# A change to a kernel

A Trainium2 kernel in raw Bass. Each change is traced through the code before it is run; then its result is given, and at the end why.

## The inputs

From the reference program:

~~~python
D_MODEL = 1024
BATCH = 1
SEQ = 256
DEPTH = 2
N_MIXERS = 2
Q_BLOCK = 128
ROPE_THETA = 10000.0
NORM_EPS = 1e-6
DIFF_HEAD_DIM = 64
DIFF_HEADS = D_MODEL // (2 * DIFF_HEAD_DIM)
DIFF_QK_WIDTH = DIFF_HEADS * 2 * DIFF_HEAD_DIM
DIFF_V_DIM = 2 * DIFF_HEAD_DIM
DIFF_V_WIDTH = DIFF_HEADS * DIFF_V_DIM
MLA_NOPE = 128
MLA_ROPE = 64
MLA_QK_DIM = MLA_NOPE + MLA_ROPE
MLA_V = 128
MLA_HEADS = D_MODEL // MLA_V
MLA_Q_LORA = 3 * D_MODEL // 8
MLA_KV_LORA = D_MODEL // 4
MLA_A_WIDTH = MLA_Q_LORA + MLA_KV_LORA + MLA_ROPE
N_GROUPS = 8
EXPERTS_PER_GROUP = 8
N_EXPERTS = N_GROUPS * EXPERTS_PER_GROUP
TOP_K = 2
EXPERT_FF = D_MODEL // 4
DEPTH_2 = 1
HEAD_DIM = 64
N_HEADS_SWA = D_MODEL // (2 * HEAD_DIM)
N_KV_SWA = max(1, N_HEADS_SWA // 4)
N_HEADS_FOX = D_MODEL // (2 * HEAD_DIM)
WINDOW = 128
BLOCK = 128
D_FF = ((8 * D_MODEL // 3 + 127) // 128) * 128
CONV_WIDTH = 3
EPS = 1e-6
NEG = -1e30
Q_A = N_HEADS_SWA * HEAD_DIM
KV_A = N_KV_SWA * HEAD_DIM
F_B = N_HEADS_FOX
def setup_inputs(seed=0):
    out = dict(first_inputs(seed))
    for name, value in second_inputs(seed + 1).items():
        if name != "x":
            out[name + "_2"] = value
    return out
def setup_inputs(seed=0):
    import zlib
    import numpy as np
    out = dict(_drawn_inputs(seed))
    spreads = {}
    factors = {'diff_lambda_k2': 4.106,
     'mla_q_a_norm': 5.603,
     'mla_kv_a_norm': 2.992,
     'mla_q_norm': 7.694,
     'mla_k_norm': 5.313,
     'moe_b_group': 3.882,
     'moe_b_expert': 3.93,
     'b_ada_2': 3.371,
     'g_attn_2': 7.717,
     'b_f_2': 3.42,
     'sinks_2': 170.309,
     'g_mlp_2': 4.803,
     'conv_b_2': 8.0}
    for name, (base, spread) in spreads.items():
        noise = np.random.default_rng([zlib.crc32(name.encode()), seed]).standard_normal(out[name].shape)
        drawn = base * np.exp(spread * noise) if base else spread * noise
        out[name] = __import__('jax').numpy.asarray(drawn.astype(out[name].dtype))
    for name, factor in factors.items():
        out[name] = (out[name] * factor).astype(out[name].dtype)
    return out
~~~

## The kernel

This version passes the check below. Parts that the changes do not touch are left out, as marked.

~~~python
import math
from contextlib import ExitStack
import numpy as np
import concourse.bass as bass
from concourse import mybir
ALU = mybir.AluOpType
ACT = mybir.ActivationFunctionType
F32 = mybir.dt.float32
I32 = mybir.dt.int32
AX = mybir.AxisListType.X
P = 128
S = 256
TT = S // P
D = 1024
DC = D // P
EPS = 1e-6
NEG = -1e30
FAR = -NEG
NB = 512
# ... lines 20 to 51 left out
def expert_tables():
# ... lines 53 to 57 left out
    def column(x):
        return np.concatenate([x, x])
    cols = [column(x) for x in (1e6 - e, e, least, first_at, 0 * e)]
    cols += [rows[0], rows[1], 0 * p]
    return np.concatenate([np.tile(np.concatenate(rows), (P, 1)), np.stack(cols, 1)], 1)
def shape_constants():
# ... lines 64 to 74 left out
    diagonal, earlier = np.where(k <= q, q - k, FAR), np.where(q + P - k < WINDOW, q + P - k, FAR)
    dist = np.concatenate([diagonal, earlier, diagonal], 1)
    before = (np.arange(P)[:, None] < np.arange(P)[None, :]).astype(np.float32)
    upto = (np.arange(P)[:, None] <= np.arange(P)[None, :]).astype(np.float32)
    parts = [np.eye(P), before, np.ones((P, P)), rope, causal, upto, dist, expert_tables()]
    return np.concatenate([p.astype(np.float32) for p in parts], 1)
KEPT = dict(ident=P, before=P, ones=P, rope=2 * TT * ROT, causal=S)
LATER = dict(upto=P, dist=SPAN, experts=2 * P + 3 * E + 8)
def build(nc, t, out):
    with ExitStack() as ctx:
        def sb(name, shape, dt=F32):
            return ctx.enter_context(nc.sbuf_tensor(name, shape, dt))
# ... lines 87 to 94 left out
        def shared(kind, total):
            if kind not in counted_up:
                counted_up[kind] = [ctx.enter_context(nc.semaphore(kind)), 0]
            signal = Signal(*counted_up[kind])
            counted_up[kind][1] += total
            return signal
        X = sb("X", [P, TT, D])
        hn = sb("hn", [P, TT, D])
# ... lines 103 to 109 left out
        stat = sb("stat", [P, 456])
# ... lines 111 to 115 left out
        ident, ones, before = at["ident"], at["ones"], at["before"]
# ... lines 117 to 139 left out
        modc = stat[:, 384:416].rearrange("p (k c) -> p k c", k=4)
        eb = pT[:, 0:FF].rearrange("p (b n) -> p b n", b=1)
        modrow = sb("modrow", [P, NB])
        order_i = A[:, 7768:7768 + E].bitcast(I32)
        over_i = A[:, 7832:7833].bitcast(I32)
        half = stat[:, 368:384]
        bank = [ctx.enter_context(nc.psum_tensor(f"bank{i}", [P, NB], F32)) for i in range(8)]
        forget_dram = nc.dram_tensor("forget_scratch", (HEADS * S,), F32, kind="Internal").ap()
        mod_dram = nc.dram_tensor("mod_scratch", (6 * D,), F32, kind="Internal").ap()
# ... lines 149 to 155 left out
            def done(self, ins):
                self.n += 1
                ins.then_inc(self.count_sem.sem, 1)
                self.eng.wait_ge(*self.count_sem(self.n))
        dv, po = Steps(dve_step), Steps(pool_step)
# ... lines 161 to 183 left out
        def slot(u):
            s = units[u][2]
            if s < RING:
                return ring[:, s, :]
            s -= RING
            if s > EXTRA:
                return spare_slots[:, s - EXTRA - 1, :]
            if s == EXTRA:
                return X[:, :, :].rearrange("p t d -> p (t d)")
            return BC[:, s * UNIT:(s + 1) * UNIT] if s < IN_BC else A[:, (s - IN_BC) * UNIT:(s - IN_BC + 1) * UNIT]
        def load_unit(sp, u):
            view, src, s, nth, earlier = units[u]
            if earlier is not None:
                sp.wait_ge(*earlier)
            sp.dma_start(view(slot(u)), src).then_inc(unit_full[s].sem, 16)
        def unit_here(pe, u):
# ... lines 200 to 208 stand in the diff
            def square(act, tt):
# ... lines 210 to 220 stand in the diff
                dve.wait_ge(*rooted(tt + 1))
                nc.vector.tensor_scalar(hn[:, tt, :], X[:, tt, :], rstd[:, tt:tt + 1], None,
                                        ALU.mult).then_inc(scaled.sem, 1)
            def turn(pe, tt):
                if late_root:
                    tile_ready(pe, tt)
                else:
                    pe.wait_ge(*scaled(tt + 1))
                rows = X if late_root else hn
                for c in range(DC):
                    i = nc.tensor.transpose(bank[4 + 2 * tt + c // 4][:, (c % 4) * P:(c % 4 + 1) * P],
                                            rows[:, tt, c:D:DC], ident)
                    if c % 4 == 3:
                        i.then_inc(turned.sem, 1)
            def evac(eng, tt, scalar):
                for s, v in extra:
                    eng.wait_ge(*s(v))
                eng.wait_ge(*turned(2 * tt + scalar + 1))
                for k in range(4):
                    c = k + 4 * scalar
                    dst, ps = hT[:, c, tt * P:(tt + 1) * P], bank[4 + 2 * tt + scalar][:, k * P:(k + 1) * P]
                    if scalar:
                        i = nc.scalar.activation(dst, ps, ACT.Identity, scale=gain[:, c:c + 1],
                                                 bias=shift[:, c:c + 1] if shift is not None else 0.0)
                    elif shift is None:
                        i = nc.vector.tensor_scalar(dst, ps, gain[:, c:c + 1], None, ALU.mult)
                    else:
                        i = nc.vector.tensor_scalar(dst, ps, gain[:, c:c + 1], shift[:, c:c + 1], ALU.mult, ALU.add)
                    i.then_inc((out_a if scalar else out_v).sem, 1)
            def column(pe, tt, c):
                pe.wait_ge(*(out_a if c >= 4 else out_v)(4 * tt + c % 4 + 1))
            def tile(pe, tt):
                column(pe, tt, 3)
                column(pe, tt, DC - 1)
# ... lines 255 to 261 stand in the diff
            products.product(pe, 0)
            norm.turn(pe, 0)
            products.product(pe, 1)
        def close_vector(dve, products, norm, first_added=True):
            if not first_added:
                products.add(dve, 0, 0)
            products.add(dve, 0, 1)
            norm.scale(dve, 0)
            products.add(dve, 1, 0)
            norm.evac(dve, 0, 0)
            products.add(dve, 1, 1)
            norm.scale(dve, 1)
            norm.evac(dve, 1, 0)
        def close_scalar(act, norm):
            for tt in range(TT):
                norm.square(act, tt)
                norm.evac(act, tt, 1)
        def close_vector_late(dve, products, norm):
            products.add(dve, 0, 1)
            products.add(dve, 1, 0)
            norm.evac(dve, 0, 0)
            products.add(dve, 1, 1)
            norm.evac(dve, 1, 0)
        def close_vector_halves(dve, products, norm):
            for nb in range(2):
                for tt in range(TT):
                    products.add(dve, tt, nb)
            for tt in range(TT):
                norm.evac(dve, tt, 0)
        def close_vector_ahead(dve, products, norm):
            for nb in range(2):
                for tt in range(TT):
                    products.add(dve, tt, nb)
            for tt in range(TT):
                norm.scale(dve, tt)
# ... lines 297 to 303 stand in the diff
            for tt in range(TT):
                for nb in range(2):
                    products.product(pe, tt, nb)
            keep_warm(pe, 7, NB, warm)
            norm.turn(pe, 0)
        def table_of(function):
            nc.scalar.activation(stat[:, 10:11], half[:, 0:1], function)
        def keep_warm(pe, b, width, times=1):
            for _ in range(times):
                nc.tensor.matmul(bank[b][:, 0:width], ident, konst[:, P:P + width], start=True, stop=True)
        class OutStage:
            def __init__(self, blocks, add_to, heads_norm=None, gain=None, by_channel=False):
                self.blocks, self.add_to, self.heads_norm, self.gain = blocks, add_to, heads_norm, gain
                self.by_channel, turns = by_channel, 0 if by_channel else TT
                self.summed, self.added = shared("block_summed", 2), shared("block_added", 2 * TT)
                self.turned = shared("turn_done", 2 * turns)
                self.out_v, self.out_a = shared("turn_out_v", turns), shared("turn_out_a", turns)
            def channel(self, tt, c):
                return hn[:, tt, c * P:(c + 1) * P] if self.by_channel else hT[:, c, tt * P:(tt + 1) * P]
            def turn_bank(self, tt, g):
                return bank[((2, 3), (5, 7))[tt][g]]
            def turn_heads(self, pe, tt, g, heads_ready):
                heads_ready(pe, tt, g)
                for k in range(4):
                    c = 4 * g + k
                    i = nc.tensor.transpose(self.turn_bank(tt, g)[:, k * P:(k + 1) * P], hn[:, tt, c * P:(c + 1) * P], ident)
                i.then_inc(self.turned.sem, 1)
            def evac_heads(self, eng, tt, g):
# ... lines 332 to 334 left out
                if g == 0 and self.gain is not None:
                    i = nc.scalar.activation(dst, ps, ACT.Identity, scale=self.gain)
                elif g == 0:
                    i = nc.scalar.activation(dst, ps, ACT.Copy)
                elif self.gain is not None:
                    i = nc.vector.tensor_scalar(dst, ps, self.gain, None, ALU.mult)
# ... lines 341 to 348 left out
            def pieces(self, pe, first, last):
                for k in range(first, last):
# ... lines 351 to 356 left out
                    i = nc.tensor.matmul(bank[2 + n][:, :], self.channel(0, c), view(slot(u))[:, c % 4, :], start=(c == 0),
                                         stop=(c == DC - 1))
                    if c == DC - 1:
                        i.then_inc(self.summed.sem, 1)
            def product(self, pe, n):
                for u, view, cn, _ in self.blocks[n][1]:
                    unit_here(pe, u)
                    g = self.blocks[n][1].index((u, view, cn, False))
                    for c in range(4 * g, 4 * g + 4):
                        self.heads_in(pe, 1, c)
                        i = nc.tensor.matmul(bank[n][:, :], self.channel(1, c), view(slot(u))[:, c % 4, :], start=(c == 0),
                                             stop=(c == DC - 1))
                    i.then_inc(unit_done.sem, 1)
            def add(self, dve, tt, n):
                if tt == 0:
                    dve.wait_ge(*self.summed(n + 1))
                else:
                    dve.wait_ge(*done_with(self.blocks[n][1][-1][0]))
                self.add_to(tt, n, bank[2 * (1 - tt) + n][:, :]).then_inc(self.added.sem, 1)
            def ready(self, eng, tt):
                eng.wait_ge(*self.added(2 * (tt + 1)))
# ... lines 378 to 426 left out
        def project_stage(name, ready, lhs, blocks, evac, fold=None, sbanks=(0, 1, 2, 3), turn_next=None, parted=None,
                          column=None, second=None, amid=None):
            st = Stage()
            copied = shared("product_copied", TT * len(blocks))
            def ps(n, tt):
                return bank[sbanks[2 * (n % 2) + tt]]
            def last_unit(n):
                return blocks[n][1][-1][0]
            def tensor(pe):
                for n, (w, parts) in enumerate(blocks):
# ... lines 437 to 440 left out
                    total = sum(p[2] for p in parts)
                    for tiles in ([(0,), (1,)] if n == 0 else [(0, 1)]):
                        if n == 0 and not column:
                            ready(pe, tiles[0])
                        seen = 0
                        for u, view, cn, keep in parts:
                            if amid and n == 1 and seen == parts[0][2]:
# ... lines 448 to 453 left out
                            for tt in tiles:
                                for c in range(cn):
                                    if split and c == cn // 2:
                                        unit_here(pe, u)
                                    if n == 0 and column:
                                        column(pe, tt, seen + c)
# ... lines 460 to 469 left out
            for n, (w, parts) in enumerate(blocks):
                if parts[-1][3]:
# ... lines 472 to 478 left out
            def drain(eng):
                for n, (w, parts) in enumerate(blocks):
# ... lines 481 to 485 left out
            st.tensor, st.drain, st.copied = tensor, drain, copied
            return st
        def square_units(w, ncols, order="(p c)", kc=DC, per=4, col0=0, nb=NB):
            src = w.rearrange("(p c) n -> p c n", c=kc) if order == "(p c)" else w.rearrange("(c p) n -> p c n", p=P)
            blocks = []
            for n0 in range(0, ncols, nb):
                wd = min(nb, ncols - n0)
                parts = []
                for c0 in range(0, kc, per):
# ... lines 495 to 498 left out
                    parts.append((u, view, cn, False))
                blocks.append((wd, parts))
            return blocks
        def turn_stage(name, ready, jobs, by=None, fill_ready=None, banks=(4, 5), signal="turn_done"):
            st = Stage()
# ... lines 504 to 509 left out
            def tensor(pe, first=0, last=len(fills)):
                if first == 0:
                    ready(pe)
                for f in range(first, last):
# ... lines 514 to 517 left out
                    for k, (src, w, dst, scale) in enumerate(fills[f]):
                        for tt in range(TT):
                            i = nc.tensor.transpose(bank[banks[f % len(banks)]][0:w, k * S + tt * P:k * S + (tt + 1) * P],
# ... lines 521 to 542 left out
            def done(eng):
                eng.wait_ge(*out_v(by_scalar.count(False)))
                eng.wait_ge(*out_a(by_scalar.count(True)))
# ... lines 546 to 548 left out
        def attention_stage(name, ready, heads, scale, bias, out, filler=None, mix=False, sink=0, squares=None,
                            turned_in=pT, heads_ready=None, beside=None, scores_first=False,
                            head_turned=None, last_turned=None):
            st = Stage()
# ... lines 553 to 560 left out
            copied, summed, stored = (shared("head_copied", items), shared("head_summed", items),
# ... lines 562 to 570 left out
            def tensor(pe):
# ... lines 572 to 596 left out
                def sum_v(i):
# ... lines 598 to 602 left out
                    if by_channel:
# ... lines 604 to 608 left out
                        x.then_inc(summed.sem, 1)
# ... lines 610 to 615 left out
                    x.then_inc(summed.sem, 1)
# ... lines 617 to 646 left out
            def vector(dve):
                def mask(i):
# ... lines 649 to 651 left out
                    for m in range(maps):
                        over_scale = bias(i, m, dve)
                        dve.wait_ge(*scored(maps * i + m + 1))
                        nc.vector.tensor_tensor_reduce(
                            out=SC[:, i % 3, m, 0:w], in0=scores(i, m)[:, 0:w], in1=over_scale, scale=-scale,
                            scalar=3e38, op0=ALU.add, op1=ALU.min, accum_out=nmax[:, i % 3, m:m + 1]).then_inc(masked.sem, 1)
# ... lines 658 to 683 left out
                def store(i):
                    tt, h, w = place(i)
                    dve.wait_ge(*summed(i + 1))
# ... lines 687 to 717 left out
            def scalar(act):
# ... lines 719 to 730 left out
                def copy(i):
                    tt, h, w = place(i)
                    act.wait_ge(*turned(i + 1))
                    if i >= 3:
                        act.wait_ge(*summed(i - 2))
# ... lines 736 to 756 left out
            def done(eng):
                eng.wait_ge(*stored(items))
# ... lines 759 to 811 left out
        n1 = norm_stage(lambda eng, tt: eng.wait_ge(*x_in[tt](16 * (2 - tt))), gains[:, 0, 0, :], extra=[(first, N_FIRST)],
                        late_root=True)
# ... lines 814 to 841 left out
        def setup_scalar(act):
# ... lines 843 to 845 left out
            nc.scalar.activation(csig, ccol, ACT.Exp, scale=-1.0).then_inc(lam_exp.sem, 1)
# ... lines 847 to 856 left out
        def square_qk(act, n):
            if n >= 4:
                return
            for tt in range(TT):
# ... lines 861 to 864 left out
                nc.scalar.activation(sq1[:, j % 2, :], qk_rows[:, tt, n * NB:(n + 1) * NB], ACT.Square).then_inc(p1_sq.sem, 1)
# ... lines 866 to 876 left out
        def rope_vector(dve):
# ... lines 878 to 893 left out
            nc.vector.tensor_copy(stat[:, 8:9], stat[:, 64:65]).then_inc(p1_qk.sem, 1)
            cond1.vector(dve, DC - 4)
        def rope_gpsimd(pool):
            for j in range(8):
# ... lines 898 to 900 left out
                nc.gpsimd.tensor_tensor(stat[:, b:b + 8], stat[:, 96:104], half[:, 0:8], ALU.pow).then_inc(p1_rs.sem, 1)
# ... lines 902 to 909 left out
        class Conditioning:
# ... lines 911 to 944 left out
            def scalar(self, act):
# ... lines 946 to 948 left out
                nc.scalar.activation(modrow[:, :], self.bank[:, :], ACT.Copy).then_inc(self.copied.sem, 1)
# ... lines 950 to 954 left out
            def ready(self, eng):
# ... lines 956 to 958 left out
        class LastValues:
# ... lines 960 to 965 left out
            def product(self, tt, c):
# ... lines 967 to 981 left out
            def copy(self, act, tt):
# ... lines 983 to 986 left out
                nc.scalar.activation(v_rows[:, tt, NB:D], bank[2][:, :], ACT.Copy,
                                     scale=n1.rstd[:, tt:tt + 1]).then_inc(self.copied.sem, 1)
# ... lines 989 to 1006 left out
        def sub_squares(act, i):
# ... lines 1008 to 1010 left out
            nc.scalar.activation(sub_sq[:, i % 2, :], hn[:, tt, h * P:(h + 1) * P], ACT.Square,
                                 accum_out=stat[:, 64 + i:65 + i]).then_inc(n_sq.sem, 1)
# ... lines 1013 to 1018 left out
        def sub_gpsimd(pool):
            for i in range(TT * HEADS):
                pool.wait_ge(*n_sq(i + 1))
                ss = stat[:, 64 + i:65 + i]
                po.done(nc.gpsimd.tensor_scalar(ss, ss, 1.0 / P, EPS, ALU.mult, ALU.add))
                nc.gpsimd.tensor_tensor(stat[:, 80 + i:81 + i], ss, half[:, 0:1], ALU.pow).then_inc(n_rs.sem, 1)
# ... lines 1025 to 1033 left out
        def moe(layer, name, x_ready, x_free, rows_free, slots_free, early, after_norm=None,
                last_vector=None, spare_first=True):
            st = Stage()
            nrm = norm_stage(x_ready, gains[:, 1, layer, :], late_root=True)
            st.norm = nrm
            gain = gains[:, 1, layer, :]
# ... lines 1040 to 1055 left out
            summed, added = shared("moe_summed", 3), shared("moe_added", 4)
# ... lines 1057 to 1132 left out
            def tensor(pe):
# ... lines 1134 to 1312 left out
                nc.tensor.matmul(HID[:, 0:P], ident, ident, start=True, stop=True).then_inc(summed.sem, 1)
# ... lines 1314 to 1316 left out
            def product(pe, tt, nb):
# ... lines 1318 to 1321 left out
                last_rows(tt, 1).then_inc(summed.sem, 1)
            def add(dve, tt, nb):
                dve.wait_ge(*summed(1 if nb == 0 else tt + 2))
                nc.vector.tensor_copy(X[:, tt, nb * NB:(nb + 1) * NB], bank[2 * tt + nb][:, :]).then_inc(added.sem, 1)
            def vector(dve):
# ... lines 1327 to 1380 left out
                def tokens(b, nth=2):
                    dve.wait_ge(*gathered(2 * b + nth))
                    nc.vector.tensor_tensor(xg[:, 0:4, :], TOKENS[0][:, :].rearrange("p (c n) -> p c n", c=4),
                                            gain[:, 0:4].unsqueeze(2).broadcast_to([P, 4, P]), ALU.mult).then_inc(tokens_v.sem, 1)
# ... lines 1385 to 1445 left out
                def block(b, m, kind, following, i=None):
# ... lines 1447 to 1485 left out
                    nc.vector.tensor_copy(yrow[:, 0:NB], SIDE[0][:, :]).then_inc(rows_v.sem, 1)
# ... lines 1487 to 1492 left out
                with dve.If(over > 0):
# ... lines 1494 to 1513 left out
                    with dve.Fori(0, E) as e:
                        with dve.Fori(0, WINDOWS) as k:
# ... lines 1516 to 1524 left out
                            nc.vector.tensor_tensor(xg[:, :, 0:CAP], SIDE[0][:, :].rearrange("p (c n) -> p c n", c=DC),
                                                    gain.unsqueeze(2).broadcast_to([P, DC, CAP]), ALU.mult).then_inc(f_x.sem, 1)
# ... lines 1527 to 1531 left out
                            nc.vector.tensor_copy(f_rows_at[:, 0:NB], SIDE[0][0:CAP, :])
                            nc.vector.tensor_copy(f_rows_at[:, NB:D], SIDE[1][0:CAP, :]).then_inc(f_rows.sem, 1)
            def scalar(act):
                for tt in range(TT):
                    act.wait_ge(*nrm.rooted(tt + 1))
                    nc.scalar.activation(tokens_by_channel[:, tt, :, :], X[:, tt, :].rearrange("p (j c) -> p c j", c=DC),
                                         ACT.Copy, scale=nrm.rstd[:, tt:tt + 1]).then_inc(hn_ready.sem, 1)
# ... lines 1539 to 1541 left out
                nc.scalar.activation(stat[:, 9:10], half[:, 0:1], ACT.Copy).then_inc(f_down.sem, 1)
                def tokens(b, nth=1):
                    act.wait_ge(*gathered(2 * b + nth))
                    for c in range(4, DC):
                        i = nc.scalar.activation(xg[:, c, :], TOKENS[1][:, (c - 4) * P:(c - 3) * P], ACT.Identity,
                                                 scale=gain[:, c:c + 1])
# ... lines 1548 to 1551 left out
                def block(b, m, kind, following, i=None):
                    act.wait_ge(*(after_ups if following is not None else after_gates)(m, kind))
                    nc.scalar.activation(eb[:, 0, :], GATE[:, 0:FF], ACT.Exp, scale=-1.0).then_inc(exped.sem, 1)
# ... lines 1555 to 1559 left out
                    nc.scalar.activation(yrow[:, NB:D], SIDE[1][:, :], ACT.Copy).then_inc(rows_a.sem, 1)
# ... lines 1561 to 1567 left out
                with act.If(over > 0):
                    with act.Fori(0, E * WINDOWS) as n:
                        act.wait_ge(*f_up(n + 1))
                        nc.scalar.activation(eb[0:CAP, 0, :], GATE[0:CAP, 0:FF], ACT.Exp, scale=-1.0).then_inc(f_exp.sem, 1)
                        act.wait_ge(*f_turned(n + 1))
                        copy_hidden(CAP).then_inc(f_hT.sem, 1)
            def sync(sp):
# ... lines 1575 to 1583 left out
                def load_block(m, kind, numbers, parts=(0, 1, 2), i=None):
                    n = kind.experts
                    for part in parts:
# ... lines 1587 to 1592 left out
                def ordered_block(m, kind, place, i=None, parts=(0, 1, 2)):
                    load_block(m, kind, numbers_of(kind, place, i), parts, i)
                def last_halves(m, place):
# ... lines 1596 to 1598 left out
                    for half in range(2):
                        for q in range(n):
# ... lines 1601 to 1605 left out
                            sp.dma_start(dst[:, :, half * NB:(half + 1) * NB], src[:, :, half * NB:(half + 1) * NB]
# ... lines 1607 to 1659 left out
                if after_norm:
                    after_norm(pool)
                pool.wait_ge(*overflow(1))
                pool.wait_ge(*rows_v(BLOCKS))
                pool.wait_ge(*rows_a(BLOCKS))
                over = pool.value_load(over_i[0:1, 0:1], min_val=0, max_val=S)
                with pool.If(over > 0):
                    with pool.Fori(0, E) as e:
                        pool.wait_ge(*f_down(e * WINDOWS + 1))
                        for k, w in enumerate((gate_w, up_w, down_w)):
                            pool.dma_start(f_weights[:, k * 2048:(k + 1) * 2048],
                                           w[bass.ds(e, 1), :, :].rearrange("e (p c) n -> p (e c n)", p=P)
                                           ).then_inc(f_full.sem, 16)
# ... lines 1673 to 1679 stand in the diff
            return lambda eng: eng.wait_ge(*stage.scored(maps * (item + 1)))
        def a1_left(eng):
            a1.ready(eng)
            eng.wait_ge(*n_sq(TT * HEADS))
        first_half, second_half = scored_by(a1, 2, HEADS + 3), scored_by(a1, 2, 2 * HEADS - 1)
        m1 = moe(0, "m1", o1.ready, a1_left, t1.ready,
                 [(0, t1.ready), (1, t1.ready), (2, first_half), (3, second_half)], 8, spare_first=False)
        m1_units = (m1_base, m1_base + 3 * E)
        n2 = norm_stage(m1.ready, gains[:, 0, 1, :], late_root=True)
        A_WIDTH = MLA_Q + MLA_KV + ROT
        def copy_a(eng, n, tt, ps):
            n2.have_root(eng)
            return nc.scalar.activation(hn[:, tt, n * NB:n * NB + ps.shape[1]], ps, ACT.Copy, scale=n2.rstd[:, tt:tt + 1])
# ... lines 1693 to 1695 left out
        def latent_scalar(act, k):
            a, b = a_parts[k]
            act.wait_ge(*pa.copied(2 * k + 2))
            for tt in range(TT):
                nc.scalar.activation(BC[:, k * 1024 + tt * 512:k * 1024 + tt * 512 + b - a], hn[:, tt, a:b], ACT.Square,
                                     accum_out=stat[:, 64 + 2 * k + tt:65 + 2 * k + tt]).then_inc(a_sq.sem, 1)
        pa = project_stage("pa", n2.tile, hT_lhs, square_units(t["mla_w_a"][0], A_WIDTH), copy_a, latent_scalar,
                           turn_next=lambda pe: n2.turn(pe, 1), column=n2.column, amid=lambda pe: t3.tensor(pe, 0, 2))
        def latent_gpsimd(pool):
            pool.wait_ge(*pe_zeroed(1))
            for k, (a, b) in enumerate(a_parts):
                pool.wait_ge(*a_sq(2 * k + 2))
                r = stat[:, 448 + 2 * k:450 + 2 * k]
                po.done(nc.gpsimd.tensor_scalar(r, stat[:, 64 + 2 * k:66 + 2 * k], 1.0 / (b - a), EPS, ALU.mult, ALU.add))
                nc.gpsimd.tensor_tensor(r, r, half[:, 0:TT], ALU.pow).then_inc(a_rs.sem, 1)
        cT = BC[:, 8192:8192 + 5 * S].rearrange("p (c s) -> p c s", c=5)
        q_turns = [(lambda tt, c=c: hn[:, tt, c:MLA_Q:3], P, cT[:, c, :], mla_gain[:, c:c + 1]) for c in range(3)]
        kv_turns = [(lambda tt, c=c: hn[:, tt, MLA_Q + c:MLA_Q + MLA_KV:2], P, cT[:, 3 + c, :], mla_gain[:, 3 + c:4 + c])
# ... lines 1714 to 1723 left out
        def copy_q(eng, n, tt, ps):
            eng.wait_ge(*a_rs(1))
            return nc.scalar.activation(q_l[:, tt, 2 * n:2 * n + 2, :], ps.rearrange("p (h d) -> p h d", h=2), ACT.Copy,
                                        scale=stat[:, 448 + tt:449 + tt])
        def copy_kv(eng, n, tt, ps):
            kv = ps.rearrange("p (h d) -> p h d", h=2)
            eng.wait_ge(*a_rs(2))
            r = stat[:, 450 + tt:451 + tt]
            nc.scalar.activation(k_l[:, tt, 2 * n:2 * n + 2, 0:NOPE], kv[:, :, 0:NOPE], ACT.Copy, scale=r)
            return nc.scalar.activation(v_l[:, tt, 2 * n:2 * n + 2, :], kv[:, :, NOPE:], ACT.Copy, scale=r)
        pq = project_stage("pq", lambda pe, tt: queries_turned(pe), lambda c, tt: cT[:, c, tt * P:(tt + 1) * P],
                           square_units(t["mla_w_qb"][0], 1536, kc=3, per=3, nb=2 * MLA_QK), copy_q,
# ... lines 1736 to 1739 left out
        for n in range(2):
            u = plan(lambda a: a.rearrange("p (c n) -> p c n", c=2), kv_src[:, :, n * 1024:(n + 1) * 1024])
            for hf in range(2):
                kv_blocks.append((NB, [(u, lambda a, hf=hf: a.rearrange("p (c n) -> p c n", c=2)[:, :, hf * NB:(hf + 1) * NB],
                                        2, hf == 0)]))
        def q_left(pe, tt):
            t3.ready(pe)
# ... lines 1747 to 1754 left out
        l_spare = (hn[:, :, :].rearrange("p t d -> p (t d)"), hT[:, :, :].rearrange("p c s -> p (c s)"))
        def l_squares(j):
            return l_spare[j % 2][:, 0:TT * L_HEADS * MLA_QK].rearrange("p (t h d) -> p t h d", t=TT, h=L_HEADS)
        def l_stat(j, a):
            a += 8 * (j % 2)
            return stat[:, a:a + TT * L_HEADS]
        def heads_scalar(act, j):
# ... lines 1762 to 1766 left out
            nc.scalar.activation(l_squares(j), x, ACT.Square).then_inc(l_sq.sem, 1)
        pkv = project_stage("pkv", q_left, lambda c, tt: cT[:, 3 + c, tt * P:(tt + 1) * P], kv_blocks, copy_kv,
                            lambda act, n: heads_scalar(act, 4 + n), second=last_q_left)
        def heads_gpsimd(pool):
            for j in range(len(l_items)):
                pool.wait_ge(*l_ss(j + 1))
                mean = l_stat(j, 100)
                po.done(nc.gpsimd.tensor_scalar(mean, l_stat(j, 68), 1.0 / MLA_QK, EPS, ALU.mult, ALU.add))
                nc.gpsimd.tensor_tensor(l_stat(j, 84), mean, half[:, 0:TT * L_HEADS], ALU.pow).then_inc(l_rs.sem, 1)
        def heads_vector(dve):
            for tt in range(TT):
                nc.vector.tensor_copy(k_l[:, tt, :, NOPE:], hn[:, tt, MLA_Q + MLA_KV:A_WIDTH].unsqueeze(1)
# ... lines 1779 to 1845 left out
        def rotary_zero_gpsimd(pool):
            m1.ready(pool, 1)
            pool.wait_ge(*n2.rooted(TT))
# ... lines 1849 to 1856 left out
        o2 = OutStage(square_units(t["mla_w_out"][0], D, order="(c p)"), add_x)
# ... lines 1858 to 1860 left out
        def rows_turned(eng):
            t4.ready(eng)
        first_half_2, second_half_2 = scored_by(a2, 1, HEADS + 3), scored_by(a2, 1, 2 * HEADS - 1)
        m2 = moe(1, "m2", o2.ready, a2.ready, rows_turned,
# ... lines 1865 to 1867 left out
        mod_in, mod_ready = sem("mod_in"), sem("mod_ready")
        b_cols = stat[:, 256:288].rearrange("p (k c) -> p k c", k=4)
        MOD = (0, 1, 3, 4)
        def load_columns(pool, k):
            m = MOD[k]
            pool.dma_start(modc[:, k, :], mod_dram[m * D:(m + 1) * D].rearrange("(p c) -> p c", c=DC)
                           ).then_inc(mod_in.sem, 16)
            pool.dma_start(b_cols[:, k, :], t["b_ada_2"][m * D:(m + 1) * D].rearrange("(p c) -> p c", c=DC)
                           ).then_inc(mod_in.sem, 16)
        def conditioning_gpsimd(pool):
            cond1.ready(pool)
            cond2.ready(pool)
            for k in range(3):
                load_columns(pool, k)
        def scale_column(k):
            dv.done(nc.vector.tensor_scalar(modc[:, 2 * k + 1, :], modc[:, 2 * k + 1, :], 1.0, None, ALU.add))
            return nc.vector.tensor_tensor(modc[:, 2 * k + 1, :], modc[:, 2 * k + 1, :], gains2[:, k, :], ALU.mult)
        def conditioning_vector(dve):
            dve.wait_ge(*mod_in(16 * 6))
            dv.done(nc.vector.tensor_tensor(modc[:, 0:3, :], modc[:, 0:3, :], b_cols[:, 0:3, :], ALU.add))
            scale_column(0).then_inc(mod_ready.sem, 1)
            dve.wait_ge(*mod_ready(1))
        def last_column_gpsimd(pool):
            cond3.ready(pool)
            load_columns(pool, 3)
        def last_column_vector(dve):
# ... lines 1894 to 1900 stand in the diff
        def wide_unit(a):
            return a.rearrange("p (c n) -> p c n", c=DC)
        def z_unit(col):
            return plan(wide_unit, in_src[:, :, col:col + 2 * P])
        z_blocks = square_units(t["w_in_2"], 264, col0=VB + 2 * P)
        kv_unit = z_unit(KA)
        z_blocks.append((P, [(kv_unit, lambda a: wide_unit(a)[:, :, P:], DC, True)]))
        z_at = (VB + 2 * P, VA)
# ... lines 1909 to 1915 stand in the diff
        for col, n in zip((QA, QA + 2 * P, QB, QB + 2 * P, KB, KB + 2 * P), (3, 1, 2, 1, 1, 0)):
            cond3.plan(n)
            turned_units.append(z_unit(col))
        class SplitValues:
            def __init__(self):
                self.unit = z_unit(VB)
                self.first, self.copied = shared("head_summed", 1), shared("product_copied", TT)
            def at(self, tt):
                return bank[(0, 3)[tt]][:, 0:2 * P]
            def product(self, tt, c):
                return nc.tensor.matmul(self.at(tt), hT[:, c, tt * P:(tt + 1) * P], wide_unit(slot(self.unit))[:, c, :],
                                        start=(c == 0), stop=(c == DC - 1))
            def first_tile(self, pe):
                unit_here(pe, self.unit)
                z_left(pe, 2)
                for c in range(DC):
                    i = self.product(0, c)
                i.then_inc(self.first.sem, 1)
            def second_tile(self, pe, k):
                for c in (2 * k, 2 * k + 1):
                    i = self.product(1, c)
# ... lines 1937 to 1948 left out
        def channel_bank(f):
            return bank[(2, 3, 0, 1, 2, 3, 2)[f]]
# ... lines 1951 to 2016 left out
        fox = stat[:, 288:288 + 5 * TT * HEADS].rearrange("p (k t h) -> p k t h", k=5, t=TT)
# ... lines 2018 to 2023 left out
        def tables_gpsimd(pool):
            m2.ready(pool, 1)
            pool.wait_ge(*n3.rooted(TT))
            pool.dma_start(upto, later["upto"]).then_inc(table3.sem, 16)
            pool.dma_start(dist, later["dist"]).then_inc(table3.sem, 16)
        def forget_vector(dve):
# ... lines 2030 to 2044 left out
            nc.vector.tensor_scalar(f_sum, bank[7][:, 0:TT * HEADS].rearrange("p (t h) -> p t h", t=TT), ROT ** 0.5, None,
# ... lines 2046 to 2048 left out
            nc.vector.tensor_copy(fT, bank[7][0:HEADS, 0:S]).then_inc(fx_rows.sem, 1)
            channels_evac(dve, 4)
        def forget_scalar(act):
            act.wait_ge(*fx(1))
            nc.scalar.activation(f_abs, f_abs, ACT.Exp, scale=-1.0).then_inc(fx_exp.sem, 1)
            act.wait_ge(*fx(2))
            nc.scalar.activation(f_abs, f_abs, ACT.Ln).then_inc(fx_log.sem, 1)
        def forget_sums(pe):
            pe.wait_ge(*table3(32))
            pe.wait_ge(*fx_ready(1))
            nc.tensor.matmul(bank[7][:, 0:HEADS], upto, f_log[:, 0, :], start=True, stop=True)
            nc.tensor.matmul(bank[7][:, HEADS:2 * HEADS], ones, f_log[:, 0, :], start=True, stop=False)
            nc.tensor.matmul(bank[7][:, HEADS:2 * HEADS], upto, f_log[:, 1, :], start=False,
                             stop=True).then_inc(fx_sum.sem, 1)
        def forget_turn(pe):
            pe.wait_ge(*fx_col(1))
            for tt in range(TT):
                i = nc.tensor.transpose(bank[7][0:HEADS, tt * P:(tt + 1) * P], f_sum[:, tt, :], ident)
# ... lines 2067 to 2090 left out
        def bias_gpsimd(pool):
            pool.wait_ge(*table3(32))
            for i in range(TT * HEADS):
# ... lines 2094 to 2098 left out
                for m in range(2):
# ... lines 2100 to 2106 left out
                    po.done(nc.gpsimd.tensor_scalar(b, fk[:, head, 0:P * (tt + 1)], -1.0, f_sum[:, tt, head:head + 1],
# ... lines 2108 to 2114 left out
        gate_rows = [BC[:, 6144:6144 + D], A[:, 5632:5632 + D]]
        gate_bias = [BC[:, 7168:7168 + D], BC[:, 6144:6144 + D]]
        scratch = [(pT[:, 0:NB], A[:, 7568:7568 + NB]), (BC[:, 7168:7168 + NB], BC[:, 7680:7680 + NB])]
        g_fin = A[:, 0:D]
        fin_in = sem("fin_in")
        def gate_gpsimd(pool, k):
            m = (2, 5)[k]
            pool.dma_start(gate_rows[k], mod_dram[m * D:(m + 1) * D].partition_broadcast(P)).then_inc(gate_in[k].sem, 16)
            pool.dma_start(gate_bias[k], t["b_ada_2"][m * D:(m + 1) * D].partition_broadcast(P)).then_inc(gate_in[k].sem, 16)
# ... lines 2124 to 2126 left out
        def gated(k):
            def add(tt, n, ps):
                xs = X[:, tt, n * NB:(n + 1) * NB]
                product = scratch[k][n]
                dv.done(nc.vector.tensor_tensor(product, ps, gate_rows[k][:, n * NB:(n + 1) * NB], ALU.mult))
                return nc.vector.tensor_tensor(xs, xs, product, ALU.add)
# ... lines 2133 to 2324 left out
        def mlp_scalar(act):
            def taps(j):
                for h in range(2):
                    for b in range(2):
                        ch = (FB_ if h == 0 else 0) + 2 * j + b
                        i = nc.scalar.activation(yv[:, h, b, :], raw[:, j % 2, h, b * S:(b + 1) * S], ACT.Identity,
                                                 scale=cw3[:, 2, ch:ch + 1], bias=cw3[:, 3, ch:ch + 1])
                    i.then_inc(up_copied.sem, 1)
            for h in range(2):
                act.wait_ge(*done_with(up_units[0][h]))
                nc.scalar.activation(raw[:, 0, h, :], bank[h][:, :], ACT.Copy).then_inc(up_copied.sem, 1)
# ... lines 2336 to 2462 left out
        def last_scalar(act):
            for k, tt in enumerate(last_order):
                act.wait_ge(*out_added(2 * k + 2))
                nc.scalar.activation(hn[:, tt, :], X[:, tt, :], ACT.Square,
                                     accum_out=stat[:, tt:tt + 1]).then_inc(last_sq.sem, 1)
# ... lines 2468 to 2482 left out
        def _(sp):
# ... lines 2484 to 2492 left out
            for k, tt in enumerate(last_order):
                sp.wait_ge(*result(k + 1))
                sp.dma_start(out[0, tt * P:(tt + 1) * P, :], hn[:, tt, :]).then_inc(final_out.sem, 16)
# ... lines 2496 to 2555 left out
        def _(dve):
            dv.eng = dve
            nc.vector.memset(pT[:, 0:NB], 0.0).then_inc(cleared.sem, 1)
# ... lines 2559 to 2637 left out
~~~

## The check

Each version is built for the chip and then run in the instruction-level simulator with its race detector on. The run must end, and the outputs must be finite and agree with the reference within bounds. A version can fail by a data race, a semaphore race, a deadlock, NaN or inf, wrong values, a read of memory that it has not written, or a refusal by the build. The simulator fills memory that was never written with NaN and refuses most reads of bytes that still belong to an earlier tile. The race detector takes semaphore waits and drains, with what follows from them, as order. Queue order serves between TensorE's matmuls and transposes, except in the row-tile case below; on another engine it does not order a compute instruction's write after an earlier compute instruction's read, whatever the distance. It also counts as data races, when nothing orders them, two engines on one PSUM bank and 32-partition quadrant, reads included; two matmuls from different row tiles of one tiling mode into one bank and quadrant; and two Pool instructions in which different Q7 cores both read or both write the same 16 partitions, the cores being counted from each operand's start partition. A wait on an engine's compute instruction covers its earlier compute instructions. Most reads of SBUF or PSUM bytes last written under another tensor's name are refused, padding included.

## Change 1, to the kernel above

~~~diff
--- before.py
+++ after.py
@@ -200,9 +200,11 @@
             pe.wait_ge(*unit_full[units[u][2]](16 * units[u][3]))
         class Stage:
             tensor = vector = scalar = gpsimd = sync = staticmethod(lambda eng: None)
-        def norm_stage(tile_ready, gain, shift=None, extra=(), late_root=False):
+        def norm_stage(tile_ready, gain, shift=None, extra=(), late_root=False, half_rows=None):
             st = Stage()
-            squares, rooted = shared("norm_squares", TT), shared("norm_rooted", TT)
+            parts = 2 if half_rows else 1
+            squares, rooted = shared("norm_squares", parts * TT), shared("norm_rooted", TT)
+            half_sums = stat[:, 4:4 + 2 * TT]
             scaled = shared("norm_scaled", 0 if late_root else TT)
             turned, out_v, out_a = shared("norm_turned", 2 * TT), shared("norm_out_v", 4 * TT), shared("norm_out_a", 4 * TT)
             ssq, rstd = stat[:, 0:TT], stat[:, 2:2 + TT]
@@ -210,11 +212,21 @@
                 tile_ready(act, tt)
                 nc.scalar.activation(hn[:, tt, :], X[:, tt, :], ACT.Square,
                                      accum_out=ssq[:, tt:tt + 1]).then_inc(squares.sem, 1)
+            def square_halves(act, tt):
+                for nb in range(2):
+                    nc.scalar.activation(hn[:, tt, nb * NB:(nb + 1) * NB], half_rows(act, tt, nb), ACT.Square, scale=D ** -0.5,
+                                         accum_out=half_sums[:, 2 * tt + nb:2 * tt + nb + 1]).then_inc(squares.sem, 1)
+            def squared(eng, n):
+                eng.wait_ge(*squares(n))
             def root(pool):
                 for tt in range(TT):
-                    pool.wait_ge(*squares(tt + 1))
+                    pool.wait_ge(*squares(parts * (tt + 1)))
                     ss, r = ssq[:, tt:tt + 1], rstd[:, tt:tt + 1]
-                    po.done(nc.gpsimd.tensor_scalar(r, ss, 1.0 / D, EPS, ALU.mult, ALU.add))
+                    if half_rows:
+                        po.done(nc.gpsimd.tensor_scalar(r, half_sums[:, 2 * tt:2 * tt + 1], half_sums[:, 2 * tt + 1:2 * tt + 2],
+                                                        EPS, ALU.add, ALU.add))
+                    else:
+                        po.done(nc.gpsimd.tensor_scalar(r, ss, 1.0 / D, EPS, ALU.mult, ALU.add))
                     nc.gpsimd.tensor_tensor(r, r, half[:, 0:1], ALU.pow).then_inc(rooted.sem, 1)
             def scale(dve, tt):
                 tile_ready(dve, tt)
@@ -255,7 +267,7 @@
             def have_root(eng):
                 eng.wait_ge(*rooted(TT))
             st.square, st.root, st.scale, st.turn, st.evac, st.tile = square, root, scale, turn, evac, tile
-            st.column = column
+            st.column, st.square_halves, st.squared = column, square_halves, squared
             st.rooted, st.have_root, st.rstd = rooted, have_root, rstd
             return st
         def close_tensor(pe, products, norm):
@@ -297,7 +309,7 @@
                 norm.evac(dve, tt, 0)
         def close_scalar_ahead(act, norm):
             for tt in range(TT):
-                norm.square(act, tt)
+                norm.square_halves(act, tt)
             for tt in range(TT):
                 norm.evac(act, tt, 1)
         def close_tensor_short(pe, products, norm, warm=0):
@@ -1673,7 +1685,10 @@
             def tile_done(eng, tt):
                 eng.wait_ge(*added(tt + 3))
             st.tensor, st.vector, st.scalar, st.gpsimd, st.sync = tensor, vector, scalar, gpsimd, sync
-            st.product, st.add, st.ready = product, add, tile_done
+            def half_rows(eng, tt, nb):
+                eng.wait_ge(*summed(1 if nb == 0 else tt + 2))
+                return bank[2 * tt + nb][:, :]
+            st.product, st.add, st.ready, st.half_rows = product, add, tile_done, half_rows
             return st
         m1_base = len(units)
         def scored_by(stage, maps, item):
@@ -1894,7 +1909,11 @@
             dve.wait_ge(*mod_in(16 * 8))
             dv.done(nc.vector.tensor_tensor(modc[:, 3, :], modc[:, 3, :], b_cols[:, 3, :], ALU.add))
             scale_column(1).then_inc(mod_ready.sem, 1)
-        n3 = norm_stage(m2.ready, modc[:, 1, :], shift=modc[:, 0, :], extra=[(mod_ready, 1)])
+        n3 = norm_stage(m2.ready, modc[:, 1, :], shift=modc[:, 0, :], extra=[(mod_ready, 1)], half_rows=m2.half_rows)
+        def z_column(pe, tt, c):
+            if tt == 0 and c == 0:
+                n3.squared(pe, 2 * TT)
+            n3.column(pe, tt, c)
         z = A[:, 0:TT * HYB_IN].rearrange("p (t n) -> p t n", t=TT)
         QA, KA, VA, QB, KB, VB, FB = 0, 512, 640, 768, 1280, 1792, 2304
         in_src = t["w_in_2"].rearrange("(p c) n -> p c n", c=DC)
@@ -1909,7 +1928,7 @@
         def copy_z(eng, n, tt, ps):
             return nc.scalar.activation(z[:, tt, z_at[n]:z_at[n] + ps.shape[1]], ps, ACT.Copy)
         pz = project_stage("pz", n3.tile, hT_lhs, z_blocks, copy_z, turn_next=lambda pe: n3.turn(pe, 1),
-                           column=n3.column, sbanks=(2, 3, 0, 1))
+                           column=z_column, sbanks=(2, 3, 0, 1))
         kT = BC[:, 0:6 * S].rearrange("p (j s) -> p j s", s=S)
         qT = BC[:, 6 * S:14 * S].rearrange("p (j s) -> p j s", s=S)
         turned_units = [kv_unit]
~~~

### Trace

1. The diff, hunk by hunk.
- `norm_stage` head: new argument `half_rows`; `norm_squares` reserves `parts * TT` counts; new view `half_sums = stat[:, 4:8]`.
- `square_halves`, `squared`, `root`: ScalarE squares `half_rows(act, tt, nb)` into `hn[:, tt, nb*512:(nb+1)*512]`, sums into `half_sums`; GpSimd waits for `squares(parts*(tt+1))` and adds two columns plus `EPS`.
- Stage fields: `square_halves` and `squared` are exported.
- `close_scalar_ahead` calls `square_halves` instead of `square`.
- `moe`: `half_rows` waits on `summed(1 if nb == 0 else tt + 2)` and returns `bank[2 * tt + nb][:, :]`.
- `n3` receives `m2.half_rows`; `z_column` makes TensorE wait for `squares(4)` at `tt == 0, c == 0`.
- `pz` uses `z_column`; its banks stay `(2, 3, 0, 1)`.

2. Counts on `norm_squares`. `shared` returns a signal at the current total and then advances it. `n3` reserves 2·2 = 4. `square_halves` increments once per `(tt, nb)`: 1, 2, 3, 4. `root` waits for 2 at `tt = 0` and 4 at `tt = 1`. Other stages have `parts = 1` and keep their old values. Does every norm that reaches `close_scalar_ahead` have `half_rows`? The call sites are left out; the printed `n1`, `n2` and the `moe` norm have none, and only `n3` does. For `n3` the reservation equals the increments.

3. Arithmetic. The Trainium skill, "ScalarE: Activation LUTs", gives an activation as the function of scale times input plus bias. With `scale = D ** -0.5 = 1/32`, each element yields x²/1024, and the two columns add up to the mean square of the 1024-wide row. `tensor_scalar(r, half0, half1, EPS, add, add)` gives mean + EPS, the value the old `ss * (1/D) + EPS` gave. `m2.add` is a plain `tensor_copy` of `bank[2 * tt + nb]` into `X[:, tt, nb*NB:(nb+1)*NB]`, so the bank holds the same numbers as `X`. The values agree.

4. Operand legality. ScalarE may read PSUM; the input is [128, 512] fp32 and the output goes to SBUF with the same shape. The GpSimd instruction has only `stat` operands, all in SBUF, all starting at partition 0, so each Q7 core keeps its own 16 partitions. `po.done` orders it before the `pow`. Nothing here calls for a refusal.

5. Columns 4 to 7 of `stat`. The printed neighbours are `ssq` 0:2, `rstd` 2:4, and single columns 8, 9, 10. `half_sums` columns are 2·tt + nb + 4 = 4, 5, 6, 7. Each is written by `accum_out` before `root` reads it: columns 4, 5 under `squares(2)`, columns 6, 7 under `squares(4)`. Whether left-out code also uses these columns cannot be read from the printed lines.

6. The removed wait. The old `square` began with `tile_ready(act, tt)`, which for `n3` is `tile_done`: `eng.wait_ge(*added(tt + 3))`. `close_vector_ahead` runs the copies in the order (nb 0, tt 0), (nb 0, tt 1), (nb 1, tt 0), (nb 1, tt 1), so `added` = 1, 2, 3, 4 belong to banks 0, 2, 1, 3. ScalarE therefore started after VectorE's reads, and it read `X`, not PSUM. `square_halves` drops this wait and has only the `summed` wait in `half_rows`.

7. Who reads banks 0 to 3, and under which wait?
- VectorE `add`: `dve.wait_ge(*summed(1 if nb == 0 else tt + 2))`, then reads `bank[2 * tt + nb][:, :]`.
- ScalarE `square_halves`: the identical wait, then reads the identical bank.

By trip:
- (tt 0, nb 0): bank 0, both wait for `summed` 1. It is the first access of each engine in this close.
- (tt 0, nb 1): bank 1, both wait for 2; VectorE's third, ScalarE's second.
- (tt 1, nb 0): bank 2, both wait for 1; VectorE's second, ScalarE's third.
- (tt 1, nb 1): bank 3, both wait for 3; last for each.

Is one engine's read ordered before the other's? `add` waits on nothing but `summed`, which TensorE increments; the diff does not touch it. ScalarE's four squares wait on nothing from VectorE. VectorE first learns of the squares in `scale`, through `rooted(tt + 1)`, which comes after all four copies. ScalarE first learns of the copies through `turned` in `evac`, after all four squares. `z_column` makes only TensorE wait. The Trainium skill, "PSUM — Partial Sum Buffer", states that two engines on one bank and quadrant collide even when both only read, and the check counts such a pair as a data race. Both reads span all 128 partitions, hence all four quadrants. Four unordered pairs follow, the first on bank 0 as soon as `summed` reaches 1.

8. Is ScalarE's read ordered after TensorE's write? `summed` rides on matmuls, for example `last_rows(tt, 1).then_inc(summed.sem, 1)`, and it is the wait the passing `add` relies on for the same bank. That side is covered by the wait in `half_rows`.

9. Later writes into banks 0 to 3. `pz` writes `bank[sbanks[2*(n % 2) + tt]]`: bank 2, then 3 for n = 0, banks 0 and 1 for n = 1. At n = 0, tt = 0, c = 0 `z_column` waits for `squares(4)`, which covers all four ScalarE reads, and TensorE's later matmuls follow it. `turn` and `keep_warm` use banks 4 to 7. The write-after-read against `pz` is closed by `n3.squared(pe, 2 * TT)`.

10. Writes to `hn`. The squares overwrite `hn[:, tt, :]`, then `scale` writes it again after `rooted(tt + 1)`, which follows `squares(2*(tt+1))` through GpSimd; both halves of the tile are covered. Do the squares now start before earlier readers of `hn` finish? They wait for `summed`, and those readers lie in left-out `moe` lines, so this is not decided here.

11. Deadlock? The chain is `summed` → squares → `root` → `scale` → `turn(0)` → `z_column`. All products are issued before `norm.turn(pe, 0)` in `close_tensor_short`, so `summed` reaches 3 without needing anything from ScalarE's squares. ScalarE finishes all squares before its first `evac`, so `squares(4)` arrives regardless of `turn(1)`. No cycle forms.

12. Weighing. Counts, values, operands and the guard for `pz` hold. The missing order between VectorE's `tensor_copy` and ScalarE's `Square` on banks 0 to 3 is present on every schedule, since no wait links them; only the left-out call sites could alter the pairing. The open points of steps 5 and 10 would at most add another fault. The version is expected to build and then fail with a data race on bank 0, two engines reading the same bank and quadrants.

Verdict before the run: it fails with a data race (chance of passing: 4 in 100).

### Result

The version failed with a data race.

~~~text
PsumBankConflict: PSUM bank conflict (core 0): Activation READ(bank0) and the earlier DVE READ(bank0) both use PSUM bank 0, partitions 0-31, and nothing orders them: the earlier instruction is DVE instruction #1070 and engine Activation is only synchronized with DVE instructions through #1069.
Prior Instruction I-5458 : DVE TensorCopy wait:S[moe_summed]>=4 out=[dt.float32@X_set:[[2048, 128], [1, 512]]] in=[dt.float32@bank0_set:[[512, 128], [1, 512]]]  update:S[moe_added]++1
Current Instruction I-3586 : ACT Activation wait:S[moe_summed]>=4 out=[dt.float32@hn_set:[[2048, 128], [1, 512]], dt.float32@stat_set+4:[[456, 128], [1, 1]]] in=[dt.float32@bank0_set:[[512, 128], [1, 512]], 0, 0.03125, 0] func=ActivationFunctionType.Square  update:S[norm_squares]++1
~~~

## Trying a fix

Step 7 found this fault. DVE instruction #1070 is `add` (0, 0), the Activation is the first `square_halves`; both read bank 0 on `moe_summed` >= 4 (base 3 plus 1). The repair is a per-bank wait on `added`, whose count for (tt, nb) is 2·nb + tt + 1.

~~~diff
--- before.py
+++ after.py
@@ -1687,5 +1687,5 @@
             st.tensor, st.vector, st.scalar, st.gpsimd, st.sync = tensor, vector, scalar, gpsimd, sync
             def half_rows(eng, tt, nb):
-                eng.wait_ge(*summed(1 if nb == 0 else tt + 2))
+                eng.wait_ge(*added(2 * nb + tt + 1))
                 return bank[2 * tt + nb][:, :]
             st.product, st.add, st.ready, st.half_rows = product, add, tile_done, half_rows
~~~

`close_vector_ahead` raises `added` to 1, 2, 3, 4 for banks 0, 2, 1, 3, so each square follows the copy of its own bank, and through that copy `summed`. The copies wait for nothing from ScalarE's squares, so no cycle forms. The first square may still start before the old `added(3)`; a left-out reader of `hn`, or a left-out use of `stat` columns 4 to 7, could show a second race. Those readers likely end before `summed` reaches 1. Chance of passing: 82 in 100.

The patched version passed the check.

The run confirms that each square now follows its bank's copy; this cures the fault (the patched version was not run on a chip). It gives up the overlap of a square with its own bank's copy. A wait of VectorE's copies on `squares` would be another place. The pass shows that, in this version, the left-out readers of `hn` are ordered before the first square, which waits for `added(1)`; it does not show the forecast's guess that they end before `summed` reaches 1. `z_column` stays, and no run tested it alone.

## Why change 1 failed

The rule that decides the case is in the check's text and in the Trainium skill, "PSUM — Partial Sum Buffer": two engines must not use one bank and quadrant unordered, even when both only read. Before the change `square` read `X` after `added(tt + 3)`, and none of its accesses touched banks 0 to 3.

A chip could be harmed too: that page reports `PSUM_COLLISION` and wrong data for a ScalarE read overlapping a VectorE read. The failing version was not run on a chip.

The trace in hindsight. The verdict before the run was right, and for the right cause. Step 7 decided it, and the message confirms the pair on bank 0. Step 6 is loose: at `tt` 0 `added(3)` covers only the copies of banks 0, 2 and 1, but `square` read `X` alone. Steps 2, 7 and 11 rested on left-out call sites; the printed `scale` 0.03125 and `bank0` operand confirm that `square_halves` runs for `n3` beside `add`. The open points of step 5 (`stat` columns 4 to 7) and step 10 (early writes to `hn`) were not met first. The patched version keeps those columns and those writes and passes, which settles both doubts for that version only, since its first square starts later, after `added(1)`. The message names only the pair on bank 0, so the failing run does not show the pairs on banks 1 to 3.

To carry over. When a change adds an engine's access to a PSUM bank, for example by moving a ScalarE read from an SBUF copy to the bank it was copied from, list every other engine that reads or writes that bank in the same 32-partition quadrants. Find an order between them that follows from waits, directly or through other engines; a shared wait on the producing matmul orders neither reader against the other.
